# A change to a kernel

A Trainium2 kernel in raw Bass. Each change is traced through the code before it is run; then its result is given, and at the end why.

## The inputs

From the reference program:

~~~python
D_MODEL = 2048
BATCH = 1
SEQ = 256
DEPTH = 2
N_META = 16
CONF_W = 1024
CONF_K = 31
SC_W = 1024
SC_K = 3
AB_SIZES = (CONF_W, CONF_W, SC_W, SC_W, SC_W)
AB_IN = sum(AB_SIZES)
GLA_HEADS = 4
GLA_DK = 128
GLA_DV = 256
GLA_QK = GLA_HEADS * GLA_DK
GLA_V = GLA_HEADS * GLA_DV
GLA_RANK = 16
GLA_GATE_NORM = 16.0
GLA_CHUNK = 64
GLA_SIZES = (GLA_QK, GLA_QK, GLA_V, GLA_V, GLA_RANK)
RW_HEADS = 16
RW_N = 64
RW_W = RW_HEADS * RW_N
RW_DECAY_RANK = 64
RW_A_RANK = 64
RW_G_RANK = 128
RW_SIZES = (RW_W, RW_W, RW_W, RW_DECAY_RANK, RW_A_RANK, RW_G_RANK)
GLA_COLS = sum(GLA_SIZES)
RW_COLS = sum(RW_SIZES)
CD_IN = GLA_COLS + RW_COLS
RW_GN_EPS = 64e-5
D_FF = 5632
FFN_K = 3
EPS = 1e-6
LN_EPS = 1e-5
N_EVEN = (DEPTH + 1) // 2
N_ODD = DEPTH // 2
_first_inputs = first_inputs
_narrow_inputs = first_inputs
DEPTH_2 = 1
BRANCH_WIDTH = 1024
N_BRANCH = 3
A_HEADS = 8
A_KEY = 128
A_VAL = BRANCH_WIDTH // A_HEADS
A_FDIM = A_HEADS * A_KEY
A_CHUNK = 64
B_HEADS = 8
B_CONV = 4
def setup_inputs(seed=0):
    out = dict(first_inputs(seed))
    for name, value in second_inputs(seed + 1).items():
        if name != "x":
            out[name + "_2"] = value
    return out
def setup_inputs(seed=0):
    import zlib
    import numpy as np
    out = dict(_drawn_inputs(seed))
    spreads = {}
    factors = {'ssd_d_2': 64.0}
    for name, (base, spread) in spreads.items():
        noise = np.random.default_rng([zlib.crc32(name.encode()), seed]).standard_normal(out[name].shape)
        drawn = base * np.exp(spread * noise) if base else spread * noise
        out[name] = jnp.asarray(drawn.astype(out[name].dtype))
    for name, factor in factors.items():
        out[name] = (out[name] * factor).astype(out[name].dtype)
    return out
~~~

## The kernel

This version passes the check below. Parts that the changes do not touch are left out, as marked.

~~~python
import numpy as np
import concourse.bass as bass
from concourse import mybir
F32 = mybir.dt.float32
F32R = mybir.dt.float32r
I32 = mybir.dt.int32
ALU = mybir.AluOpType
ACT = mybir.ActivationFunctionType
P = 128
D = 2048
DK = D // P
META, SEQ = 16, 256
T = META + SEQ
TILES = [(0, META), (META, P), (META + P, P)]
CW = 1024 // P
# ... lines 16 to 18 left out
FH = FF // 2
EPS, LN_EPS, GN_EPS = 1e-6, 1e-5, 64e-5
GLA_CHUNK, GLA_H, GLA_SCALE, GLA_NORM = 64, 4, 128.0 ** -0.5, 16.0
RW_CHUNK, RW_N = 32, 64
# ... lines 23 to 25 left out
PART = 8
RING, SLOTS = 8, 4
AHEAD = SLOTS - 1
LEVELS = [1, 2, 4, 8, 16, 32, 64]
VECTORS = [
# ... lines 31 to 38 left out
VOFF, NROWS = {}, 0
for _name, _rows in VECTORS:
    VOFF[_name] = NROWS
    NROWS += _rows
ROW_GROUPS = (NROWS + P - 1) // P
def order(*names):
    return {name: n + 1 for n, name in enumerate(names)}
# ... lines 46 to 53 left out
def plan(a):
# ... lines 55 to 57 left out
    ab, cd, w2 = a["ab_w_in"][0], a["cd_w_in"][0], a["w_in_2"][0]
    ph = {}
    ph["ab_gate"] = Phase(2, tiles(ab, 1024, 4))
    ph["ab_val"] = Phase(2, tiles(ab, 0, 4))
    ph["ab_s"] = Phase(2, tiles(ab, 2048, 4) + tiles(ab, 3072, 4) + tiles(ab, 4096, 4))
    ph["ab_out"] = Phase(4, tiles(a["ab_w_out"][0], 0, 4))
    def ffn(layer):
        for f in range(2):
            up = a["ffn_w_up"][layer]
# ... lines 67 to 69 left out
            half = FH // 2
# ... lines 71 to 78 left out
    ph["gla"] = Phase(6, tiles(cd, 0, 4))
    ph["glr"] = Phase(1, [(DK, META, lambda i: cdv[:, :, GLA_GLR:GLA_COLS])])
    ph["rw"] = Phase(6, tiles(cd, GLA_COLS, 4))
    ph["rw_low"] = Phase(1, tiles(cd, GLA_COLS + 24 * P, 2))
    ph["cd_out"] = Phase(4, tiles(a["cd_w_out"][0], 0, 4))
    ffn(1)
    w2v = w2.rearrange("(k p) n -> p k n", p=P)
    ph["in_a"] = Phase(8, tiles(w2, 0, 4))
# ... lines 87 to 107 left out
def build(nc, a, out, stop=None):
    ph = plan(a)
# ... lines 110 to 122 left out
    x_hi, x_off = place("x_hi", [P, DK, T], F32R)
    x_lo, _ = place("x_lo", [P, DK, T], F32R)
    work2, _ = place("work2", [P, 2 * DK * T], F32, x_off)
    vec, _ = place("vec", [P, NROWS])
    ident, _ = place("ident", [P, P])
# ... lines 128 to 139 left out
    dskip, _ = place("dskip", [P, CW])
# ... lines 141 to 145 left out
    ps = nc.alloc_psum_tensor("ps", [P, 8, 512], F32)
# ... lines 147 to 155 left out
    def col(name, tile=0):
        first = VOFF[name]
        if isinstance(tile, int):
            return vec[:, first + tile:first + tile + 1]
        return vec[:, first:][:, bass.ds(tile, 1)]
    def cols(name, n, tile=0):
        return vec[:, VOFF[name] + tile:VOFF[name] + tile + n]
    sem = nc.alloc_semaphore
    loaded = [sem(f"loaded{r}") for r in range(RING)]
    rounded = sem("rounded")
    split = sem("split")
    multiplied = sem("multiplied")
# ... lines 168 to 174 stand in the diff
    norm_sum, norm_std, norm_xn = sem("norm_sum"), sem("norm_std"), sem("norm_xn")
    hid_tap, hid_silu, hid_made = sem("hid_tap"), sem("hid_silu"), sem("hid_made")
    hid_hi_made, hid_lo_made = sem("hid_hi_made"), sem("hid_lo_made")
    side_in = sem("side_in")
    seg_made = sem("seg_made")
    padded = sem("padded")
    out_turned, out_kept, out_stored = sem("out_turned"), [sem(f"out_kept{b}") for b in range(2)], sem("out_stored")
    gates_made, products_made, tile_summed = sem("gates_made"), sem("products_made"), [sem(f"tile_summed{b}") for b in range(2)]
    def trio(name):
        return sem(f"{name}_vector"), sem(f"{name}_scalar"), sem(f"{name}_tensor")
    def meet(eng, name):
        eng.drain().then_inc(met, 1)
        eng.wait_ge(met, 4 * MEETINGS[name])
# ... lines 188 to 195 stand in the diff
            for v, (u, k0, kt) in enumerate(p.parts):
                j, w, src = p.base + v, p.jobs[u][1], p.jobs[u][2]
                sp.wait_ge(split, i * n + (j + 1))
                settle(sp)
                sp.dma_start(raw[:, j % RING, 0:kt, 0:w], src(i)[:, k0:k0 + kt, :]).then_inc(loaded[j % RING], 16)
# ... lines 201 to 205 left out
    def round_part(act, p, i, v, kt):
        j, n = p.base + v, len(p.parts)
        act.wait_ge(loaded[j % RING], i * (16 * n // RING) + 16 * (j // RING + 1))
        act.wait_ge(multiplied, i * n + (j + 1))
        nc.scalar.activation(w_hi[:, j % SLOTS, 0:kt], raw[:, j % RING, 0:kt], ACT.Copy).then_inc(rounded, 1)
    def split_part(dve, p, i, v, kt):
        j = p.base + v
        dve.wait_ge(rounded, i * len(p.parts) + (j + 1))
        nc.vector.tensor_tensor(w_lo[:, j % SLOTS, 0:kt], raw[:, j % RING, 0:kt],
                                w_hi[:, j % SLOTS, 0:kt].bitcast(F32), ALU.subtract).then_inc(split, 1)
# ... lines 216 to 255 left out
        eng.wait_ge(drained[bank(name, u)], i * (per // 2) + ((first + u) // 2 + 2))
    def phases_out(eng, name):
# ... lines 258 to 268 stand in the diff
                bank_free(pe, name, i, u)
                multiply_job(pe, p, i, u, ps[0:w, bank(name, u), 0:n_cols],
                             lambda k: operand(u, k), kt, w, True, True)
        if p.n == 1:
            body(0)
        else:
            with pe.Fori(0, p.n) as i:
                body(i)
# ... lines 277 to 280 left out
    def keep_results(act, name, to):
        p = ph[name]
        def work(i, u):
            result_ready(act, p, i, u)
            w, dst = p.jobs[u][1], to(i, u)
            nc.scalar.activation(dst, ps[0:w, bank(name, u), 0:dst.shape[-1]], ACT.Copy).then_inc(drained[bank(name, u)], 1)
# ... lines 287 to 302 left out
    sq_made, sq_used, sq_summed = sem("sq_made"), [sem(f"sq_used{b}") for b in range(2)], sem("sq_summed")
    BEHIND = {"ab_out": 0, "down01": 1, "cd_out": 2, "down11": 3, "out": 4}
    def square_tile(act, name, i, u, per, c0):
        act.wait_ge(sq_used[u % 2], i * (per // 2) + (BEHIND[name] * (DK // 2) + u // 2 + 1))
        nc.scalar.activation(sq_tile[:, u % 2, c0:T], tile_of(h, u, i, per)[:, c0:T], ACT.Square).then_inc(sq_made, 1)
    def sum_squares(pool, name, c0):
        pool.wait_ge(norm_sum, (1, 2, 3, 4, 6)[BEHIND[name]])
        nc.gpsimd.memset(sq_sum, 0.0)
        with pool.Fori(0, DK // 2) as i:
            for b in range(2):
                pool.drain()
                pool.wait_ge(sq_made, i * 2 + (BEHIND[name] * DK + b + 1))
                nc.gpsimd.tensor_tensor(sq_sum[:, c0:T], sq_sum[:, c0:T], sq_tile[:, b, c0:T], ALU.add).then_inc(sq_used[b], 1)
        pool.drain().then_inc(sq_summed, 1)
# ... lines 317 to 327 left out
    def norm_scalar(act, n, c0, split_out, behind=None, after=None):
# ... lines 329 to 335 left out
        nc.scalar.activation(ps[:, 3, 0:w], ps[:, 2, 0:w], ACT.Sqrt, bias=eps[:, 0:1], scale=1.0 / D).then_inc(norm_std, 1)
        for g in range(4) if split_out else ():
            t = slice(4 * g, 4 * g + 4)
            act.wait_ge(norm_xn, 4 * n + g + 1)
            nc.scalar.activation(x_hi[:, t, 0:w], xn[:, t, 0:w], ACT.Copy).then_inc(norm_hi[n], 1)
    def norm_vector(dve, n, c0, gain, to=None):
        w = T - c0
        def low(g):
            t = slice(4 * g, 4 * g + 4)
            dve.wait_ge(norm_hi[n], g + 1)
            nc.vector.tensor_tensor(x_lo[:, t, 0:w], xn[:, t, 0:w], x_hi[:, t, 0:w].bitcast(F32), ALU.subtract).then_inc(norm_lo[n], 1)
# ... lines 347 to 366 left out
    def ffn_scalar(act, layer, f):
        name, n0 = f"up{layer}{f}", (2 * layer + f) * FH
        p = ph[name]
        def high(i, s):
            act.wait_ge(hid_made, i * 2 + (n0 + s + 1))
            nc.scalar.activation(tile_of(hid_hi, s, i, 2), f_hid[:, s], ACT.Copy).then_inc(hid_hi_made, 1)
        def work(i, u):
# ... lines 374 to 377 left out
            nc.scalar.activation((f_gate if is_gate else f_val)[:, s], ps[:, bank(name, u), 0:T], ACT.Copy,
                                 scale=ffn_tap(layer, f, 2, is_gate, i, s)).then_inc(hid_tap, 1)
            if not is_gate:
                result_out(act, name, i, u - 1)
                nc.scalar.activation(f_act[:, s], f_gate[:, s], ACT.Silu).then_inc(hid_silu, 1)
# ... lines 383 to 391 left out
    def ffn_vector(dve, layer, f):
        name, n0 = f"up{layer}{f}", (2 * layer + f) * FH
        p = ph[name]
        def low(i, s):
            dve.wait_ge(hid_hi_made, i * 2 + (n0 + s + 1))
            nc.vector.tensor_tensor(tile_of(hid_lo, s, i, 2), f_hid[:, s], tile_of(hid_hi, s, i, 2).bitcast(F32),
                                    ALU.subtract).then_inc(hid_lo_made, 1)
        def work(i, u):
# ... lines 400 to 402 left out
            dst, acc = (f_gate if is_gate else f_val), ps[:, bank(name, u), 0:T]
# ... lines 404 to 421 left out
        def add(i, u):
            if u % 2:
                result_ready(dve, p2, i, u)
                t = tile_of(h, u // 2, i, 2)
# ... lines 426 to 432 stand in the diff
        with pe.Fori(0, p.n) as i:
            for u, (kt, w, _) in enumerate(p.jobs):
# ... lines 435 to 437 left out
                multiply_job(pe, p, i, u, ps[:, bank(name, u // 2), 0:T],
                             lambda k: (hid_hi[:, part * half + k, :], hid_lo[:, part * half + k, :]),
                             kt, w, part == 0, part == 1)
    ab_sig, ab_sb, ab_sc = view(arena, 0, CW, T), view(arena, 2176, CW, T), view(arena, 4352, CW, T)
    ab_conv = view(arena, 6528, CW, T)
    ab_a = view(arena, 8704, CW, T + CONF_K - 1)
# ... lines 444 to 452 stand in the diff
            result_ready(act, p, i, u)
            nc.scalar.activation(tile_of(ab_sig, u, i, 4), ps[:, bank("ab_gate", u), 0:T],
                                 ACT.Sigmoid).then_inc(drained[bank("ab_gate", u)], 1)
        run_phase(act, p, gate, round_part)
        run_phase(act, ph["ab_val"], None, round_part)
        p2 = ph["ab_s"]
        def keep(i, u):
            if u < 8:
                result_ready(act, p2, i, u)
                nc.scalar.activation(tile_of(ab_sb if u < 4 else ab_sc, u % 4, i, 4), ps[:, bank("ab_s", u), 0:T],
                                     ACT.Copy).then_inc(drained[bank("ab_s", u)], 1)
        run_phase(act, p2, keep, round_part)
    def ab_in_vector(dve):
# ... lines 466 to 474 left out
        def conv(i, u):
# ... lines 476 to 481 left out
            src, dst = tile_of(ab_a, tile, i, 4), tile_of(ab_conv, tile, i, 4)
# ... lines 483 to 491 left out
    def ab_in_pool(pool):
        phases_out(pool, "ab_s")
        for tile in (3, 7):
            nc.gpsimd.tensor_copy(ab_conv[:, tile], col("ab_conf_dw_b", tile).to_broadcast([P, T]))
            with pool.Fori(0, CONF_K) as t:
                nc.gpsimd.tensor_tensor(ab_tap, ab_a[:, tile][:, bass.ds(t, T)], col("ab_conf_dw", t * CW + tile).to_broadcast([P, T]), ALU.mult)
                pool.drain()
# ... lines 499 to 504 stand in the diff
                if t == 0:
                    nc.vector.tensor_scalar(dst, ab_s[:, k, 0:T], wt, None, ALU.mult)
                else:
                    nc.vector.scalar_tensor_tensor(out=dst, in0=ab_s[:, k, t:t + T], scalar=wt, in1=dst,
# ... lines 509 to 543 stand in the diff
        mm.then_inc(ab_t, 1)
        pe.wait_ge(ab_act, AB_S["squared"])
# ... lines 546 to 559 left out
    o_gla = view(arena, 16256, CW, T)
# ... lines 561 to 572 left out
    def gla_prepare_vector(dve):
# ... lines 574 to 578 left out
        nc.vector.scalar_tensor_tensor(out=g_x, in0=g_x, scalar=0.0, in1=g_e, op0=ALU.min,
                                       op1=ALU.subtract).then_inc(gla_v, 1)
# ... lines 581 to 601 left out
    def gla_prepare_scalar(act):
# ... lines 603 to 605 left out
        nc.scalar.activation(g_e, g_e, ACT.Exp, scale=-1.0)
        act.drain()
        nc.scalar.activation(g_e, g_e, ACT.Ln, bias=eps[:, 3:4]).then_inc(gla_s, 1)
        act.wait_ge(gla_v, GLA_V["summed"])
        nc.scalar.activation(g_x, g_cum, ACT.Exp, scale=1.0 / GLA_NORM).then_inc(gla_s, 1)
        nc.scalar.activation(g_e, g_cum, ACT.Exp, scale=-1.0 / GLA_NORM).then_inc(gla_s, 1)
# ... lines 612 to 614 left out
        nc.scalar.activation(g_end, g_end, ACT.Exp, scale=1.0 / GLA_NORM).then_inc(gla_s, 1)
        nc.scalar.activation(zg[:, 16:24], zg[:, 16:24], ACT.Silu).then_inc(gla_s, 1)
# ... lines 617 to 655 left out
    def gla_heads_tensor(pe):
        pe.wait_ge(gla_s, GLA_S["gate"])
        with pe.Fori(0, GLA_H) as hd:
# ... lines 659 to 672 left out
            for u in range(2):
                for c, (c0, cn) in enumerate(CHUNK_AT):
                    tt = (c + 1) // 2
                    t0, n = TILES[tt]
# ... lines 677 to 683 left out
    def gla_end_vector(dve):
        dve.wait_ge(gle_s, GLE_S["rstd"])
# ... lines 686 to 698 left out
        nc.scalar.activation(g_x, g_x, ACT.Exp, scale=-0.5).then_inc(gle_s, 1)
# ... lines 700 to 706 left out
    ZW = T + 1
    zr = view(arena, 0, 26, ZW)
    zt = zr[:, :, 1:ZW]
    NP = 2
    NH = 2 * NP
    CH = [(0, META)] + [(META + RW_CHUNK * c, RW_CHUNK) for c in range(SEQ // RW_CHUNK)]
# ... lines 713 to 719 left out
    r_f = r_prev
# ... lines 721 to 727 left out
    r_state = view(work2, 7168, 8, NP, RW_N)
# ... lines 729 to 759 left out
    def rw_vector(dve):
# ... lines 761 to 764 left out
        with dve.Fori(0, 8 // NP) as q:
# ... lines 766 to 816 left out
            for tt, (t0, n) in enumerate(TILES):
# ... lines 818 to 821 left out
                for p_ in range(NP):
                    B, hs = 4 * p_, slice(2 * p_, 2 * p_ + 2)
                    dve.wait_ge(rw_t, TT + RW_T[f"x{tt}{p_}"])
                    src = ps[0:n, B + 2:B + 4, 0:n]
# ... lines 826 to 859 left out
                for p_ in range(NP):
                    B = 4 * p_
# ... lines 862 to 865 left out
                    if n == P:
                        nc.vector.tensor_tensor(r_f[:, p_, t0:t0 + n], r_ar[:, p_, 1, t0:t0 + n], ps[:, B, 0:n], ALU.add)
                        c = 4 * (tt - 1)
                        for hh in range(2):
                            rows = slice(64 * hh, 64 * hh + 64)
# ... lines 871 to 946 left out
    def rw_tensor(pe):
        pe.wait_ge(rws_s, RWS_S["low"])
        with pe.Fori(0, 8 // NP) as q:
# ... lines 950 to 966 left out
            pe.wait_ge(rw_v, V + RW_V["ready"])
# ... lines 968 to 970 left out
            for tt, (t0, n) in enumerate(TILES):
# ... lines 972 to 988 left out
                for p_ in tiles_:
                    B = 4 * p_
# ... lines 991 to 994 left out
                    for hh in range(2):
                        rows, cols_ = slice(64 * hh, 64 * hh + 64), slice(t0, t0 + n)
# ... lines 997 to 1033 left out
                for p_ in tiles_:
                    B = 4 * p_
                    waits(p_, None, "gh")
                    for hh in range(2):
                        hd, rows = 2 * p_ + hh, slice(64 * hh, 64 * hh + 64)
# ... lines 1039 to 1042 left out
                    for c in range(n // step):
                        for hh in range(2):
                            hd, rows = 2 * p_ + hh, slice(64 * hh, 64 * hh + 64)
                            s = slice(c * step, (c + 1) * step)
                            b_end, k_end, v = r_tok[s, p_, 1, rows], r_tok[s, p_, 2, rows], r_tok[s, p_, 3, rows]
                            if n == P:
                                nc.tensor.matmul(ps[rows, B + c, 2 * P:2 * P + RW_N], r_gh[s, hd, 0:RW_N], b_end, start=True, stop=True)
                            added = ps[rows, B + c, 2 * P + RW_N:3 * P]
                            nc.tensor.matmul(added, k_end, v, start=True, stop=False)
                            mm = nc.tensor.matmul(added, b_end, r_gh[s, hd, RW_N:], start=False, stop=True)
                    done(mm)
# ... lines 1054 to 1072 stand in the diff
        y, sq = zt[:, 8:16], view(arena, 7104, CW, T)
        dve.wait_ge(rwf_t, RWF_T["sums"])
# ... lines 1075 to 1077 left out
        dve.wait_ge(rwf_s, RWF_S["rstd"])
# ... lines 1079 to 1086 left out
    def rw_end_scalar(act):
        y, sq = zt[:, 8:16], view(arena, 7104, CW, T)
        act.wait_ge(rwf_v, RWF_V["centred"])
# ... lines 1090 to 1093 left out
        nc.scalar.activation(sq, sq, ACT.Exp, scale=-0.5).then_inc(rwf_s, 1)
    def rw_end_tensor(pe):
        y, sq = zt[:, 8:16], view(arena, 7104, CW, T)
        for k in range(CW):
            mm = nc.tensor.matmul(ps[:, k, 0:T], pair_ones[:], y[:, k], start=True, stop=True)
        mm.then_inc(rwf_t, 1)
        pe.wait_ge(rwf_s, RWF_S["squared"])
# ... lines 1101 to 1115 stand in the diff
        keep_results(act, name, lambda i, u: tile_of(to, c0 + u, i, 4)[:, -S2:])
    def causal_conv(dve, src, dst, weight, bias, tile, step, i, n):
        s, d = tile_of(src, tile, i, step), tile_of(dst, tile, i, step)
        for t in range(CONV_K):
            w = col(weight, i * step + (t * n + tile))
# ... lines 1121 to 1166 left out
    hge_s, hge_t = sem("hge_scalar"), sem("hge_tensor")
# ... lines 1168 to 1170 left out
    def hgrn_vector(dve):
# ... lines 1172 to 1184 left out
        def keep_scores(level):
            for half in range(2):
                dve.wait_ge(hg_t, HG_T[f"x{level}{half}"])
# ... lines 1188 to 1193 left out
        for level, m in enumerate(LEVELS, 1):
            for half in range(2):
                dve.wait_ge(hg_s, HG_S[f"e{level}{half}"])
# ... lines 1197 to 1218 left out
        dve.wait_ge(hge_s, HGE_S["rstd"])
# ... lines 1220 to 1224 left out
    def hgrn_scalar(act):
        done = lambda ins: ins.then_inc(hg_s, 1)
        done(nc.scalar.activation(h_k, h_b, ACT.Sigmoid, scale=-1.0))
        nc.scalar.activation(h_e, h_b, ACT.Abs)
        act.drain()
        nc.scalar.activation(h_e, h_e, ACT.Exp, scale=-1.0)
        act.drain()
        done(nc.scalar.activation(h_e, h_e, ACT.Ln, bias=eps[:, 3:4]))
        for level, m in enumerate(LEVELS, 1):
            for half in range(2):
                act.wait_ge(hg_v, HG_V[f"d{level}{half}"])
# ... lines 1236 to 1242 left out
        with act.Fori(0, NH2 // HB) as g:
            t = g * len(HGH_T)
            act.wait_ge(hgh_t, t + HGH_T["turned"])
            nc.scalar.activation(h_vtok, ps[:, 0:2].rearrange("p a (b c) -> p (a b) c", c=P), ACT.Copy).then_inc(hgh_s, 1)
            act.wait_ge(hgh_t, t + HGH_T["mixed"])
            nc.scalar.activation(h_o[:, bass.ds(g * HB, HB)], ps[:, 4:6].rearrange("p a (b c) -> p (a b) c", c=S2),
                                 ACT.Copy).then_inc(hgh_s, 1)
# ... lines 1250 to 1254 left out
        nc.scalar.activation(h_k, h_k, ACT.Exp, scale=-0.5).then_inc(hge_s, 1)
    def hgrn_tensor(pe):
        for level in range(8):
            for half in range(2):
                if level == 0:
                    pe.wait_ge(hg_s, HG_S["k"])
                else:
                    pe.wait_ge(hg_v, HG_V[f"m{level}{half}"])
# ... lines 1263 to 1324 left out
        nc.scalar.activation(lam, lam, ACT.Exp, scale=-1.0).then_inc(lru_s, 1)
# ... lines 1326 to 1328 left out
        for half, t in enumerate(HALF):
# ... lines 1330 to 1333 left out
        for half, t in enumerate(HALF):
# ... lines 1335 to 1345 left out
        for half, t in enumerate(HALF):
# ... lines 1347 to 1351 left out
        for half, t in enumerate(HALF):
# ... lines 1353 to 1422 left out
    def ssd_in_scalar(act):
        keep_results(act, "dt", lambda i, u: c_dt)
        in_keep(act, "in_xbc", c_pad)
        nc.scalar.activation(c_e, c_dt, ACT.Abs, bias=small[:, 0:1])
        act.drain()
        nc.scalar.activation(c_e, c_e, ACT.Exp, scale=-1.0).then_inc(ssd_s, 1)
        in_keep(act, "in_cz", c_z)
    def ssd_vector(dve):
# ... lines 1431 to 1435 left out
        with dve.Fori(0, GROUPS) as g:
# ... lines 1437 to 1439 left out
            nc.vector.tensor_tensor(c_cb, ps[:, 7, 0:S2].rearrange("p (a b) -> p a b", b=P),
                                    le[:].unsqueeze(1).to_broadcast([P, TOKT, P]), ALU.mult).then_inc(sg_v, 1)
# ... lines 1442 to 1480 left out
        dve.wait_ge(ssd_s, SSD_S["std"])
# ... lines 1482 to 1486 left out
    def ssd_scalar(act):
# ... lines 1488 to 1492 left out
        with act.Fori(0, CW // AT_ONCE) as n:
# ... lines 1494 to 1499 left out
            for e in range(AT_ONCE):
                act.wait_ge(sp_t, t + SP_T[f"state{e}"])
                nc.scalar.activation(c_state[:, e], ps[:, 5, e * P:(e + 1) * P], ACT.Copy).then_inc(sp_s, 1)
# ... lines 1503 to 1506 left out
    def ssd_tensor(pe):
        pe.wait_ge(ssd_s, SSD_S["to_end"])
        for n, src in enumerate((c_cum, c_dt, c_dec)):
# ... lines 1510 to 1514 left out
        with pe.Fori(0, GROUPS) as g:
# ... lines 1516 to 1521 left out
            with pe.Fori(0, PAIRS // AT_ONCE) as r:
# ... lines 1523 to 1536 left out
                for e in range(AT_ONCE):
                    pe.wait_ge(sp_s, s + SP_S[f"state{e}"])
                    for hh in range(2):
                        rows = slice(64 * hh, 64 * hh + 64)
# ... lines 1541 to 1547 left out
        pe.wait_ge(ssd_s, SSD_S["squared"])
        for k in range(CW):
            mm = nc.tensor.matmul(ps[:, k // PAIRS, 0:S2], ones[:], c_sq[:, k], start=(k % PAIRS == 0), stop=(k % PAIRS == PAIRS - 1))
        mm.then_inc(ssd_t, 1)
    branches = view(arena, 12288, 24, S2)
# ... lines 1553 to 1559 stand in the diff
    def cat_vector(dve):
# ... lines 1561 to 1567 stand in the diff
            u, n, is_branch = q // 6, (q % 6) // 2, q % 2
            if q % 6 == 5:
                act.wait_ge(tile_summed[u], i + 2)
                square_tile(act, "out", i, u, 2, META)
# ... lines 1572 to 1577 stand in the diff
        p = ph["out"]
        def work(i, q):
            u, n, is_branch = q // 6, (q % 6) // 2, q % 2
            if is_branch:
# ... lines 1582 to 1589 left out
        run_phase(dve, p, work, split_part, last=True)
    def out_tensor(pe):
        p = ph["out"]
        with pe.Fori(0, p.n) as i:
# ... lines 1594 to 1599 stand in the diff
    x_in, meta_in = view(arena, 0, TOKT, D), arena[0:META, 4096:4096 + D]
    rows_in = view(arena, 6144, ROW_GROUPS, P)
# ... lines 1602 to 1615 stand in the diff
                g, p0 = (first + r) // P, (first + r) % P
# ... lines 1617 to 1645 stand in the diff
            nc.vector.tensor_copy(vec[:, b * 512:b * 512 + n], ps[:, b, 0:n])
        dve.drain()
# ... lines 1648 to 1671 stand in the diff
            pe.wait_ge(norm_xn, 4 * 6 + b % 4 + 1)
            for k in range(4):
                mm = nc.tensor.transpose(ps[:, (b + 4) % 8, k * P:(k + 1) * P], xn[:, k0 + k, j * P:(j + 1) * P], ident[:])
            mm.then_inc(out_turned, 1)
    def end_keep(eng, parity):
        for b in range(parity, 8, 2):
            eng.wait_ge(out_turned, b + 1)
            dst = stage_out[:, b // 4, (b % 4) * 512:(b % 4 + 1) * 512]
            if parity:
                nc.scalar.activation(dst, ps[:, (b + 4) % 8, :], ACT.Copy).then_inc(out_kept[1], 1)
            else:
                nc.vector.tensor_copy(dst, ps[:, (b + 4) % 8, :]).then_inc(out_kept[0], 1)
# ... lines 1684 to 1703 left out
        for t0, step, n in starts:
            nc.gpsimd.memset(seg[:, t0:t0 + (n - 1) * step + 1:step], 0.0)
        pool.drain().then_inc(seg_made, 1)
    def start_pool(pool):
# ... lines 1708 to 1740 left out
        for hh in range(2):
            rows = slice(64 * hh, 64 * hh + 64)
# ... lines 1743 to 1757 left out
    def level_pool(pool):
        scan_starts(pool, 3, [(0, P, TOKT)])
        nc.gpsimd.memset(level_mask, 1.0)
        triangle(pool, level_mask[:, 0], P, 1, 0)
        triangle(pool, level_mask[:, 0], P, -1, 0)
        for level, m in enumerate(LEVELS, 1):
            triangle(pool, level_mask[:, level], 2 * m, 0, 0)
            v = level_mask[:, level].rearrange("p (a b) -> p a b", b=2 * m)
            pool.drain()
            nc.gpsimd.affine_select(out=v, in_=v, pattern=[[2 * m, P // (2 * m)], [0, 2 * m]], compare_op=ALU.is_ge, fill=0.0,
                                    base=m - 1, channel_multiplier=-1)
            pool.drain()
            nc.gpsimd.memset(v[:, :, 0:m], 0.0)
# ... lines 1771 to 1777 left out
    def ssd_pool(pool):
        nc.gpsimd.memset(c_pad[:, :, 0:CONV_K - 1], 0.0).then_inc(padded, 1)
    block = nc.Block()
    with block:
# ... lines 1782 to 1787 left out
        def _(act):
            start_loads(act)
            start_scalar(act)
            meet(act, "setup")
            norm_scalar(act, 0, 0, True)
# ... lines 1793 to 1799 stand in the diff
            for f in range(2):
                ffn_scalar(act, 0, f)
            meet(act, "ffn0")
            norm_scalar(act, 2, 0, True, "down01")
            keep_results(act, "gla", lambda i, u: tile_of(zg, u, i, 4))
# ... lines 1805 to 1810 left out
            keep_results(act, "rw", lambda i, u: tile_of(zt, u, i, 4))
            keep_results(act, "rw_low", lambda i, u: tile_of(zt, 24 + u, i, 4))
            meet(act, "rw_in")
            rw_mix_scalar(act)
            rw_scalar(act)
# ... lines 1816 to 1822 stand in the diff
            for f in range(2):
                ffn_scalar(act, 1, f)
            meet(act, "ffn1")
# ... lines 1826 to 1834 left out
            meet(act, "rglru")
            ssd_in_scalar(act)
            meet(act, "in_c")
# ... lines 1838 to 1844 stand in the diff
            end_keep(act, 1)
        @block.vector
        def _(dve):
            start_vector(dve)
            meet(dve, "setup")
            norm_vector(dve, 0, 0, lambda k: col("norm_mix", k))
# ... lines 1851 to 1857 stand in the diff
            for f in range(2):
                ffn_vector(dve, 0, f)
            meet(dve, "ffn0")
            norm_vector(dve, 2, 0, lambda k: col("norm_mix", DK + k))
# ... lines 1862 to 1867 left out
            meet(dve, "gla")
            rw_in_vector(dve)
            meet(dve, "rw_in")
            rw_vector(dve)
# ... lines 1872 to 1878 stand in the diff
            for f in range(2):
                ffn_vector(dve, 1, f)
            meet(dve, "ffn1")
            norm_vector(dve, 4, META, lambda k: col("norm_final", k), lambda k: h[:, k, META:T])
# ... lines 1883 to 1890 left out
            meet(dve, "rglru")
            ssd_in_vector(dve)
            meet(dve, "in_c")
# ... lines 1894 to 1900 stand in the diff
            end_keep(dve, 0)
        @block.tensor
        def _(pe):
            start_tensor(pe)
# ... lines 1905 to 1915 stand in the diff
                ffn_tensor(pe, 0, f)
# ... lines 1917 to 1923 stand in the diff
            gla_end_tensor(pe)
            meet(pe, "gla")
            for name in ("rw", "rw_low"):
                multiply_phase(pe, name, T)
            meet(pe, "rw_in")
# ... lines 1929 to 1936 stand in the diff
                ffn_tensor(pe, 1, f)
# ... lines 1938 to 1944 stand in the diff
            for name in ("in_bx", "in_bz"):
                multiply_phase(pe, name, S2)
            meet(pe, "in_b")
            lru_tensor(pe)
            meet(pe, "rglru")
            for name in ("dt", "in_xbc", "in_cz"):
                multiply_phase(pe, name, S2)
# ... lines 1952 to 1958 stand in the diff
            end_tensor(pe)
# ... lines 1960 to 1970 stand in the diff
                pool.sem_inc(sq_used[b], 1)
            for name in MEETINGS:
# ... lines 1973 to 1984 left out
~~~

## The check

Each version is built for the chip and then run in the instruction-level simulator with its race detector on. The run must end, and the outputs must be finite and agree with the reference within bounds. A version can fail by a data race, a semaphore race, a deadlock, NaN or inf, wrong values, a read of memory that it has not written, or a refusal by the build. The simulator fills memory that was never written with NaN and refuses most reads of bytes that still belong to an earlier tile.

## Change 1, to the kernel above

~~~diff
--- before.py
+++ after.py
@@ -168,7 +168,7 @@
     drained = [sem(f"drained{b}") for b in range(2)]
     met = sem("met")
     params_in, masks_made = sem("params_in"), sem("masks_made")
-    rows_turned, rows_kept = sem("rows_turned"), sem("rows_kept")
+    rows_turned = sem("rows_turned")
     x_turned, x_kept = sem("x_turned"), [sem(f"x_kept{b}") for b in range(2)]
     norm_sq, norm_hi, norm_lo = ({n: sem(f"norm_{what}{n}") for n in which}
                                  for what, which in (("sq", (0, 4, 5)), ("hi", (0, 1, 2, 3, 5)), ("lo", (0, 1, 2, 3, 5))))
@@ -188,8 +188,8 @@
     passed = sem("passed")
     def settle(eng):
         eng.sem_inc(passed, 1)
-    MEETINGS = order("setup", "ab_in", "ab", "ab_out", "ffn0", "gla_in", "gla", "rw_in", "rw", "cd_cat", "cd_out", "ffn1",
-                     "in_a", "hgrn", "in_b", "rglru", "in_c", "ssd", "cat", "out")
+    MEETINGS = order("setup", "ab_in", "ab_out", "ffn0", "gla_in", "gla", "rw_in", "rw", "cd_out", "ffn1",
+                     "in_a", "hgrn", "in_b", "rglru", "in_c", "ssd", "out")
     def load_phase(sp, p):
         n = len(p.parts)
         def body(i):
@@ -258,11 +258,11 @@
         first = results[name][0]
         for b in range(2):
             eng.wait_ge(drained[b], (first - b + 1) // 2 + 1)
-    def multiply_phase(pe, name, n_cols, norm=None):
+    def multiply_phase(pe, name, n_cols, ready=None):
         p = ph[name]
         def operand(u, k):
-            if norm is not None and u == 0 and k % 4 == 0:
-                pe.wait_ge(norm_lo[norm], k // 4 + 1)
+            if ready is not None and u == 0 and k % 4 == 0:
+                pe.wait_ge(ready, k // 4 + 1)
             return x_hi[:, k, 0:n_cols], x_lo[:, k, 0:n_cols]
         def body(i):
             for u, (kt, w, _) in enumerate(p.jobs):
@@ -426,7 +426,7 @@
                 nc.vector.tensor_tensor(t, ps[:, bank(name2, u // 2), 0:T], t, ALU.add).then_inc(drained[bank(name2, u // 2)], 1)
         run_phase(dve, p2, add, split_part)
     def ffn_tensor(pe, layer, f):
-        multiply_phase(pe, f"up{layer}{f}", T, None if f else 2 * layer + 1)
+        multiply_phase(pe, f"up{layer}{f}", T, None if f else norm_lo[2 * layer + 1])
         name, half = f"down{layer}{f}", FH // 2
         p = ph[name]
         pe.wait_ge(hid_lo_made, (2 * layer + f + 1) * FH)
@@ -444,9 +444,10 @@
     ab_s = view(arena, 11136, CW, T + SC_K - 1)
     ab_tap = arena[:, 13328:13328 + T]
     ab_v, ab_act, ab_t = trio("ab")
-    AB_V = order("s_made", "centred", "normed")
-    AB_S = order("s_hi", "mean", "squared", "std", "a_made", "a_hi")
+    AB_V = order("centred", "s_made", "normed0", "normed1")
+    AB_S = order("mean", "squared", "std", "s_hi", "a_hi0", "a_hi1")
     AB_T = order("sums", "squares")
+    ab_lo = sem("ab_lo")
     def ab_in_scalar(act):
         p = ph["ab_gate"]
         def gate(i, u):
@@ -499,6 +500,9 @@
                 nc.gpsimd.tensor_tensor(ab_conv[:, tile], ab_conv[:, tile], ab_tap, ALU.add)
                 pool.drain()
     def ab_vector(dve):
+        dve.wait_ge(ab_act, AB_S["mean"])
+        mean = ps[:, 4, 0:T].unsqueeze(1).to_broadcast([P, CW, T])
+        nc.vector.tensor_tensor(ab_conv, ab_conv, mean, ALU.subtract).then_inc(ab_v, 1)
         for t in range(SC_K):
             for k in range(CW):
                 wt, dst = col("ab_sc_dw", t * CW + k), ab_sig[:, k]
@@ -509,35 +513,38 @@
                                                    op0=ALU.mult, op1=ALU.add)
             dve.drain()
         nc.vector.tensor_tensor(ab_sb, ab_sb, ab_sig, ALU.mult).then_inc(ab_v, 1)
-        dve.drain()
-        dve.wait_ge(ab_act, AB_S["s_hi"])
-        nc.vector.tensor_tensor(x_lo[:, CW:DK], ab_sb, x_hi[:, CW:DK].bitcast(F32), ALU.subtract)
-        dve.wait_ge(ab_act, AB_S["mean"])
-        mean = ps[:, 4, 0:T].unsqueeze(1).to_broadcast([P, CW, T])
-        nc.vector.tensor_tensor(ab_conv, ab_conv, mean, ALU.subtract).then_inc(ab_v, 1)
         dve.wait_ge(ab_act, AB_S["std"])
         nc.vector.reciprocal(ps[:, 5, 0:T], ps[:, 5, 0:T])
         dve.drain()
-        rstd = ps[:, 5, 0:T].unsqueeze(1).to_broadcast([P, CW, T])
-        nc.vector.tensor_tensor(ab_conv, ab_conv, rstd, ALU.mult).then_inc(ab_v, 1)
-        dve.wait_ge(ab_act, AB_S["a_hi"])
-        nc.vector.tensor_tensor(x_lo[:, 0:CW], ab_conv, x_hi[:, 0:CW].bitcast(F32), ALU.subtract)
+        rstd = ps[:, 5, 0:T].unsqueeze(1).to_broadcast([P, 4, T])
+        for half in range(2):
+            t = slice(4 * half, 4 * half + 4)
+            nc.vector.tensor_tensor(ab_conv[:, t], ab_conv[:, t], rstd, ALU.mult).then_inc(ab_v, 1)
+        for half in range(2):
+            t = slice(4 * half, 4 * half + 4)
+            dve.wait_ge(ab_act, AB_S[f"a_hi{half}"])
+            nc.vector.tensor_tensor(x_lo[:, t], ab_conv[:, t], x_hi[:, t].bitcast(F32), ALU.subtract).then_inc(ab_lo, 1)
+        for half in range(2):
+            t = slice(4 * half, 4 * half + 4)
+            x = slice(CW + 4 * half, CW + 4 * half + 4)
+            nc.vector.tensor_tensor(x_lo[:, x], ab_sb[:, t], x_hi[:, x].bitcast(F32), ALU.subtract).then_inc(ab_lo, 1)
     def ab_scalar(act):
-        act.wait_ge(ab_v, AB_V["s_made"])
-        nc.scalar.activation(x_hi[:, CW:DK], ab_sb, ACT.Copy).then_inc(ab_act, 1)
         act.wait_ge(ab_t, AB_T["sums"])
         nc.scalar.activation(ps[:, 4, 0:T], ps[:, 2, 0:T], ACT.Copy, scale=1.0 / 1024).then_inc(ab_act, 1)
         act.wait_ge(ab_v, AB_V["centred"])
         nc.scalar.activation(ab_sc, ab_conv, ACT.Square).then_inc(ab_act, 1)
         act.wait_ge(ab_t, AB_T["squares"])
         nc.scalar.activation(ps[:, 5, 0:T], ps[:, 3, 0:T], ACT.Sqrt, bias=eps[:, 1:2], scale=1.0 / 1024).then_inc(ab_act, 1)
-        act.wait_ge(ab_v, AB_V["normed"])
-        for k in range(CW):
-            mm = nc.scalar.activation(ab_conv[:, k], ab_conv[:, k], ACT.Silu, scale=col("ab_conf_ln_g", k),
-                                      bias=col("ab_conf_ln_b", k))
-        mm.then_inc(ab_act, 1)
-        act.drain()
-        nc.scalar.activation(x_hi[:, 0:CW], ab_conv, ACT.Copy).then_inc(ab_act, 1)
+        act.wait_ge(ab_v, AB_V["s_made"])
+        nc.scalar.activation(x_hi[:, CW:DK], ab_sb, ACT.Copy).then_inc(ab_act, 1)
+        for half in range(2):
+            act.wait_ge(ab_v, AB_V[f"normed{half}"])
+            for k in range(4 * half, 4 * half + 4):
+                nc.scalar.activation(ab_conv[:, k], ab_conv[:, k], ACT.Silu, scale=col("ab_conf_ln_g", k),
+                                     bias=col("ab_conf_ln_b", k))
+            act.drain()
+            t = slice(4 * half, 4 * half + 4)
+            nc.scalar.activation(x_hi[:, t], ab_conv[:, t], ACT.Copy).then_inc(ab_act, 1)
     def ab_tensor(pe):
         for k in range(CW):
             mm = nc.tensor.matmul(ps[:, 2, 0:T], ones[:], ab_conv[:, k], start=(k == 0), stop=(k == CW - 1))
@@ -1054,19 +1061,22 @@
             for p_ in range(NP):
                 pe.wait_ge(rw_v, V + RW_V[f"fe2{p_}"])
                 pe.wait_ge(rw_s, S + RW_S[f"add2{p_}"])
+            def outputs(c):
+                t0, n = CH[c]
+                for p_ in range(NP):
+                    for hh in range(2):
+                        rows = slice(64 * hh, 64 * hh + 64)
+                        mm = nc.tensor.matmul(ps[rows, 2 + 2 * p_ + hh, t0:t0 + n], r_state[rows, c - 1, p_], r_f[rows, p_, t0:t0 + n], start=True, stop=True)
+                return mm
             for c in range(2, 9):
                 pe.wait_ge(rw_v, V + RW_V[f"s{c - 1}"])
                 for p_ in range(NP):
                     mm = nc.tensor.matmul(ps[:, c % 2, p_ * RW_N:(p_ + 1) * RW_N], r_trans[:, c - 2, p_], r_state[:, c - 2, p_], start=True, stop=True)
                 done(mm)
+                outputs(c - 1)
             pe.wait_ge(rw_v, V + RW_V["s8"])
             settle(pe)
-            for p_ in range(NP):
-                for hh in range(2):
-                    rows = slice(64 * hh, 64 * hh + 64)
-                    for c in range(1, 9):
-                        t0, n = CH[c]
-                        mm = nc.tensor.matmul(ps[rows, 2 + 2 * p_ + hh, t0:t0 + n], r_state[rows, c - 1, p_], r_f[rows, p_, t0:t0 + n], start=True, stop=True)
+            mm = outputs(8)
             done(mm)
             pe.wait_ge(rw_v, V + RW_V["end"])
     def rw_end_vector(dve):
@@ -1101,15 +1111,16 @@
         for k in range(CW):
             mm = nc.tensor.matmul(ps[:, k, 0:T], pair_ones[:], sq[:, k], start=True, stop=True)
         mm.then_inc(rwf_t, 1)
-    cd_s = sem("cd_cat_scalar")
-    CD_S = order("hi")
+    cd_hi, cd_lo = sem("cd_hi"), sem("cd_lo")
+    CD_GROUPS = [o_gla[:, 0:4], o_gla[:, 4:8], zt[:, 8:12], zt[:, 12:16]]
     def cd_cat_vector(dve):
-        dve.wait_ge(cd_s, CD_S["hi"])
-        nc.vector.tensor_tensor(x_lo[:, 0:CW], o_gla, x_hi[:, 0:CW].bitcast(F32), ALU.subtract)
-        nc.vector.tensor_tensor(x_lo[:, CW:DK], zt[:, 8:16], x_hi[:, CW:DK].bitcast(F32), ALU.subtract)
+        for g, src in enumerate(CD_GROUPS):
+            dve.wait_ge(cd_hi, g + 1)
+            x = slice(4 * g, 4 * g + 4)
+            nc.vector.tensor_tensor(x_lo[:, x], src, x_hi[:, x].bitcast(F32), ALU.subtract).then_inc(cd_lo, 1)
     def cd_cat_scalar(act):
-        nc.scalar.activation(x_hi[:, 0:CW], o_gla, ACT.Copy)
-        nc.scalar.activation(x_hi[:, CW:DK], zt[:, 8:16], ACT.Copy).then_inc(cd_s, 1)
+        for g, src in enumerate(CD_GROUPS):
+            nc.scalar.activation(x_hi[:, 4 * g:4 * g + 4], src, ACT.Copy).then_inc(cd_hi, 1)
     S2 = SEQ
     TOKT = S2 // P
     def in_keep(act, name, to, c0=0):
@@ -1553,7 +1564,7 @@
     cat_hi = act_hi[:].rearrange("p (k t) -> p k t", t=S2)
     cat_lo = act_lo[:].rearrange("p (k t) -> p k t", t=S2)
     gate, prod = view(arena, 12288, 2, 3, S2), view(arena, 12288 + 6 * S2, 2, 3, S2)
-    cat_hi_made = sem("cat_hi_made")
+    cat_hi_made, cat_lo_made = sem("cat_hi_made"), sem("cat_lo_made")
     def cat_scalar(act):
         for n in range(3):
             nc.scalar.activation(cat_hi[:, 8 * n:8 * n + 8], branches[:, 8 * n:8 * n + 8], ACT.Copy).then_inc(cat_hi_made, 1)
@@ -1561,7 +1572,7 @@
         for n in range(3):
             dve.wait_ge(cat_hi_made, n + 1)
             t = slice(8 * n, 8 * n + 8)
-            nc.vector.tensor_tensor(cat_lo[:, t], branches[:, t], cat_hi[:, t].bitcast(F32), ALU.subtract)
+            nc.vector.tensor_tensor(cat_lo[:, t], branches[:, t], cat_hi[:, t].bitcast(F32), ALU.subtract).then_inc(cat_lo_made, 1)
     def out_scalar(act):
         p = ph["out"]
         def work(i, q):
@@ -1572,6 +1583,7 @@
             if not is_branch:
                 result_ready(act, p, i, q)
                 act.wait_ge(tile_summed[u], i + 1)
+                act.wait_ge(cat_lo_made, 3)
                 nc.scalar.activation(gate[:, u, n], ps[:, q % 6, 0:S2], ACT.Sigmoid).then_inc(gates_made, 1)
         run_phase(act, p, work, round_part, last=True)
     def out_vector(dve):
@@ -1594,6 +1606,8 @@
             for q, (kt, w, _) in enumerate(p.jobs):
                 u, n, is_branch = q // 6, (q % 6) // 2, q % 2
                 pe.wait_ge(products_made if is_branch else gates_made, i * 6 + (3 * u + n + 1))
+                if is_branch:
+                    pe.wait_ge(cat_lo_made, n + 1)
                 operand = (cat_hi, cat_lo, 8 * n) if is_branch else (x_hi, x_lo, 0)
                 multiply_job(pe, p, i, q, ps[:, q % 6, 0:S2],
                              lambda k: (operand[0][:, operand[2] + k, 0:S2], operand[1][:, operand[2] + k, 0:S2]), kt, w, True, True)
@@ -1602,14 +1616,18 @@
     d_row = arena[0:1, 8000:8016]
     stage_out = view(arena, 6144, TOKT, D)
     d_turned, start_v, a_exp = sem("d_turned"), sem("start_vector"), sem("a_exp")
-    PARAM_DMAS = 5 + sum((VOFF[name] + n - 1) // P - VOFF[name] // P + 1 for name, n in VECTORS)
+    input_in = sem("input_in")
+    PARAM_DMAS = 3 + sum((VOFF[name] + n - 1) // P - VOFF[name] // P + 1 for name, n in VECTORS)
     def flat_rows(ap):
         names = "abcd"[:len(ap.shape)]
         flat = ap.rearrange(f"{' '.join(names)} -> ({' '.join(names)})") if len(ap.shape) > 1 else ap
         return flat.rearrange("(k p) -> k p", p=P)
     def start_loads(act):
-        def load(dst, src):
-            act.dma_start(dst, src).then_inc(params_in, 16)
+        def load(dst, src, arrived=params_in):
+            act.dma_start(dst, src).then_inc(arrived, 16)
+        load(meta_in, a["meta"], input_in)
+        for j in range(TOKT):
+            load(x_in[:, j], a["x"][0, j * P:(j + 1) * P, :], input_in)
         for name, n in VECTORS:
             src, first, r = flat_rows(a[name]), VOFF[name], 0
             while r < n:
@@ -1617,29 +1635,32 @@
                 m = min(n - r, P - p0)
                 load(rows_in[p0:p0 + m, g], src[r:r + m])
                 r += m
-        load(x_in, a["x"][0].rearrange("(j p) d -> p j d", p=P))
-        load(meta_in, a["meta"])
         load(small[:, 0:1], a["ssd_dt_bias_2"].rearrange("a n -> n a"))
         load(small[:, 1:2], a["ssd_a_log_2"].rearrange("a n -> n a"))
         load(d_row, a["ssd_d_2"])
     def start_tensor(pe):
         pe.wait_ge(masks_made, 1)
+        pe.wait_ge(input_in, 16 * (1 + TOKT))
+        for k in range(DK):
+            if k >= 4:
+                pe.wait_ge(x_kept[k % 2], (k - 4) // 2 + 1)
+            c = slice(k * P, (k + 1) * P)
+            nc.tensor.transpose(ps[:, 4 + k % 4, 0:META], meta_in[:, c], ident[0:META, 0:META])
+            for j in range(TOKT):
+                mm = nc.tensor.transpose(ps[:, 4 + k % 4, META + j * P:META + (j + 1) * P], x_in[:, j, c], ident[:])
+            mm.then_inc(x_turned, 1)
         pe.wait_ge(params_in, 16 * PARAM_DMAS)
         for g in range(ROW_GROUPS):
             n = min(P, NROWS - g * P)
             mm = nc.tensor.transpose(ps[:, g // 4, (g % 4) * P:(g % 4) * P + n], rows_in[0:n, g], ident[0:n, 0:n])
         mm.then_inc(rows_turned, 1)
         nc.tensor.matmul(ps[:, 3, 0:16], ones[0:1, :], d_row, start=True, stop=True).then_inc(d_turned, 1)
-        pe.wait_ge(rows_kept, 1)
-        for k in range(DK):
-            if k >= 8:
-                pe.wait_ge(x_kept[k % 2], (k - 8) // 2 + 1)
-            c = slice(k * P, (k + 1) * P)
-            nc.tensor.transpose(ps[:, k % 8, 0:META], meta_in[:, c], ident[0:META, 0:META])
-            for j in range(TOKT):
-                mm = nc.tensor.transpose(ps[:, k % 8, META + j * P:META + (j + 1) * P], x_in[:, j, c], ident[:])
-            mm.then_inc(x_turned, 1)
     def start_vector(dve):
+        for k in range(0, DK, 2):
+            dve.wait_ge(x_turned, k + 1)
+            nc.vector.tensor_copy(h[:, k], ps[:, 4 + k % 4, 0:T]).then_inc(x_kept[0], 1)
+        for v in range(AHEAD):
+            split_part(dve, ph["ab_gate"], 0, v, PART)
         dve.wait_ge(rows_turned, 1)
         for b in range((ROW_GROUPS + 3) // 4):
             n = min(512, NROWS - b * 512)
@@ -1648,24 +1669,18 @@
         dve.wait_ge(d_turned, 1)
         for hh in range(2):
             rows = slice(64 * hh, 64 * hh + 64)
-            mm = nc.vector.tensor_copy(dskip[rows, :], ps[rows, 3, hh:16:2])
-        mm.then_inc(rows_kept, 1)
+            nc.vector.tensor_copy(dskip[rows, :], ps[rows, 3, hh:16:2])
         nc.vector.tensor_scalar(omka[:], cols("cd_rw_ka", CW), -1.0, 1.0, ALU.mult, ALU.add)
-        for k in range(0, DK, 2):
-            dve.wait_ge(x_turned, k + 1)
-            nc.vector.tensor_copy(h[:, k], ps[:, k % 8, 0:T]).then_inc(x_kept[0], 1)
         dve.wait_ge(a_exp, 1)
         nc.vector.tensor_scalar(small[:, 2:3], small[:, 3:4], -1.0, None, ALU.mult)
+    def start_scalar(act):
+        for k in range(1, DK, 2):
+            act.wait_ge(x_turned, k + 1)
+            nc.scalar.activation(h[:, k], ps[:, 4 + k % 4, 0:T], ACT.Copy).then_inc(x_kept[1], 1)
         for v in range(AHEAD):
-            split_part(dve, ph["ab_gate"], 0, v, PART)
-    def start_scalar(act):
+            round_part(act, ph["ab_gate"], 0, v, PART)
         act.wait_ge(params_in, 16 * PARAM_DMAS)
         nc.scalar.activation(small[:, 3:4], small[:, 1:2], ACT.Exp).then_inc(a_exp, 1)
-        for k in range(1, DK, 2):
-            act.wait_ge(x_turned, k + 1)
-            nc.scalar.activation(h[:, k], ps[:, k % 8, 0:T], ACT.Copy).then_inc(x_kept[1], 1)
-        for v in range(AHEAD):
-            round_part(act, ph["ab_gate"], 0, v, PART)
     def end_tensor(pe):
         for b in range(8):
             j, k0 = b // 4, 4 * (b % 4)
@@ -1793,7 +1808,6 @@
             ab_in_scalar(act)
             meet(act, "ab_in")
             ab_scalar(act)
-            meet(act, "ab")
             square_residual(act, "ab_out")
             meet(act, "ab_out")
             norm_scalar(act, 1, 0, True, "ab_out")
@@ -1816,7 +1830,6 @@
             rw_end_scalar(act)
             meet(act, "rw")
             cd_cat_scalar(act)
-            meet(act, "cd_cat")
             square_residual(act, "cd_out")
             meet(act, "cd_out")
             norm_scalar(act, 3, 0, True, "cd_out")
@@ -1838,7 +1851,6 @@
             ssd_scalar(act)
             meet(act, "ssd")
             cat_scalar(act)
-            meet(act, "cat")
             out_scalar(act)
             meet(act, "out")
             norm_scalar(act, 6, META, False, "out")
@@ -1851,7 +1863,6 @@
             ab_in_vector(dve)
             meet(dve, "ab_in")
             ab_vector(dve)
-            meet(dve, "ab")
             add_residual(dve, "ab_out")
             meet(dve, "ab_out")
             norm_vector(dve, 1, 0, lambda k: col("norm_ffn", k))
@@ -1872,7 +1883,6 @@
             rw_end_vector(dve)
             meet(dve, "rw")
             cd_cat_vector(dve)
-            meet(dve, "cd_cat")
             add_residual(dve, "cd_out")
             meet(dve, "cd_out")
             norm_vector(dve, 3, 0, lambda k: col("norm_ffn", DK + k))
@@ -1894,7 +1904,6 @@
             ssd_vector(dve)
             meet(dve, "ssd")
             cat_vector(dve)
-            meet(dve, "cat")
             out_vector(dve)
             meet(dve, "out")
             norm_vector(dve, 6, META, lambda k: col("final_norm_w_2", k), lambda k: xn[:, k, 0:S2])
@@ -1905,11 +1914,10 @@
             meet(pe, "setup")
             norm_tensor(pe, 0, 0)
             for name in ("ab_gate", "ab_val", "ab_s"):
-                multiply_phase(pe, name, T, 0 if name == "ab_gate" else None)
+                multiply_phase(pe, name, T, norm_lo[0] if name == "ab_gate" else None)
             meet(pe, "ab_in")
             ab_tensor(pe)
-            meet(pe, "ab")
-            multiply_phase(pe, "ab_out", T)
+            multiply_phase(pe, "ab_out", T, ab_lo)
             meet(pe, "ab_out")
             norm_tensor(pe, 1, 0, "ab_out")
             for f in range(2):
@@ -1917,7 +1925,7 @@
             meet(pe, "ffn0")
             norm_tensor(pe, 2, 0, "down01")
             for name in ("gla", "glr"):
-                multiply_phase(pe, name, T, 2 if name == "gla" else None)
+                multiply_phase(pe, name, T, norm_lo[2] if name == "gla" else None)
             meet(pe, "gla_in")
             gla_prepare_tensor(pe)
             gla_heads_tensor(pe)
@@ -1929,8 +1937,7 @@
             rw_tensor(pe)
             rw_end_tensor(pe)
             meet(pe, "rw")
-            meet(pe, "cd_cat")
-            multiply_phase(pe, "cd_out", T)
+            multiply_phase(pe, "cd_out", T, cd_lo)
             meet(pe, "cd_out")
             norm_tensor(pe, 3, 0, "cd_out")
             for f in range(2):
@@ -1938,7 +1945,7 @@
             meet(pe, "ffn1")
             norm_tensor(pe, 4, META, "down11")
             norm_tensor(pe, 5, META)
-            multiply_phase(pe, "in_a", S2, 5)
+            multiply_phase(pe, "in_a", S2, norm_lo[5])
             meet(pe, "in_a")
             hgrn_tensor(pe)
             meet(pe, "hgrn")
@@ -1952,7 +1959,6 @@
             meet(pe, "in_c")
             ssd_tensor(pe)
             meet(pe, "ssd")
-            meet(pe, "cat")
             out_tensor(pe)
             meet(pe, "out")
             norm_tensor(pe, 6, META, "out")
@@ -1960,11 +1966,12 @@
         @block.gpsimd
         def _(pool):
             behind = {
-                "setup": lambda: ab_in_pool(pool), "ab": lambda: sum_squares(pool, "ab_out", 0),
+                "setup": lambda: ab_in_pool(pool), "ab_in": lambda: sum_squares(pool, "ab_out", 0),
                 "ab_out": lambda: sum_squares(pool, "down01", 0), "ffn0": lambda: gla_pool(pool), "gla": lambda: rw_pool(pool),
-                "rw": lambda: level_pool(pool), "cd_cat": lambda: sum_squares(pool, "cd_out", 0),
+                "rw": lambda: (sum_squares(pool, "cd_out", 0), level_pool(pool)),
                 "cd_out": lambda: sum_squares(pool, "down11", META), "ffn1": lambda: hgrn_pool(pool), "hgrn": lambda: lru_pool(pool),
-                "rglru": lambda: ssd_pool(pool), "cat": lambda: sum_squares(pool, "out", META),
+                "rglru": lambda: ssd_pool(pool),
+                "ssd": lambda: (pool.wait_ge(cat_lo_made, 3), sum_squares(pool, "out", META)),
             }
             start_pool(pool)
             for b in range(2):
~~~

### Trace

1. Hunks in order.
- `rows_kept` goes. MEETINGS loses "ab", "cd_cat" and "cat".
- `multiply_phase` takes a semaphore `ready`; callers pass `norm_lo[...]`, `ab_lo` or `cd_lo`.
- ab_*: AB_V and AB_S are reordered, `ab_conv` is handled in halves, and `x_lo` is published in four groups through `ab_lo`. Banks 2 to 5 are used.
- rw_tensor: `outputs(c)` is interleaved with the state chain, in banks 2 to 5 beside banks 0 and 1.
- cd_cat: four groups, `cd_hi` and `cd_lo`.
- cat/out: `cat_lo_made` is added, with waits on ACT, PE and Pool.
- Start: `input_in`, two x DMAs, x transposes first in banks 4 to 7, parameter transposes afterwards.
- Pool: `sum_squares` starts at "ab_in", "rw" and "ssd"; `level_pool` moves behind the second of these.

2. Start counts. `load(meta_in, ..., input_in)` plus `TOKT` = 2 loads give 3 DMAs, or 48; PE waits `16 * (1 + TOKT)` = 48. The former constant 5 counted x, meta, two `small` and `d_row`; 3 remain. Each wait takes the full total, since, by the Trainium skill's DMA page, DMAs in flight on one semaphore can fill each other's partial counts. `x_in` covers arena 0 to 4096, `meta_in` 4096 to 6144, `rows_in` starts at 6144: disjoint.

3. Start banks. k=0..3 write banks 4..7 freely. k=4 waits `x_kept[0]` ≥ 1, the copy of k=0 out of bank 4. k=5 waits `x_kept[1]` ≥ 1, that of k=1. k=9 waits `x_kept[1]` ≥ 3, copies 1, 3, 5; bank 5 was last used by k=5. k=15 waits (11)//2+1 = 6, copies 1..11; bank 7 was last used by k=11. Correct. May the row transposes collide with the last copies? They use bank `g // 4`, and d uses bank 3. Twelve row groups fit in banks 0 to 2, under the d slot that already stood at 3, so neither touches 4 to 7. With `rows_kept` gone nothing in start reuses banks 0 to 3, and the next PE user is past "setup", where DVE has drained.

4. Start deadlock? DVE now splits before `rows_turned`. `split_part` waits `rounded`, and ACT rounds before its `params_in` wait. PE reaches the rows after x, needing `x_kept`. All DMAs were issued by ACT in `start_loads` before it waits. `round_part` needs `multiplied` ≥ 1..3, an initial credit whose line is left out; the earlier version also consumed it before "setup". No cycle appears.

5. ab counts. DVE increments: centred 1, s_made 2, normed0 3, normed1 4. ACT: mean 1, squared 2, std 3, s_hi 4, a_hi0 5, a_hi1 6. Both match the new orders. Cycle test: PE sums, ACT mean, DVE centred, ACT squared, PE squares, ACT std; DVE computes s_made without further waits, then std; ACT s_hi waits 2; normed0/1; a_hi0/1; x_lo. It runs through.

6. ab hazards. The normalisation reads `ab_conv` written by the centring; the conv's `dve.drain()` calls and the one after reciprocal lie between. `ab_sb` is written before that last drain and read for x_lo after it. Square now writes `ab_sc` (4352 to 6528) while DVE convolves; DVE reads `ab_s` (11136 on) and `ab_sig` (0 to 2176), writes `ab_sig` and `ab_sb` (to 4352). Disjoint. Silu and Copy are separated by `act.drain()`. Bank 4 is read by DVE before centred; bank 5 is handed from ACT to DVE by std. The halves' multiply has one PSUM input, legal on VectorE.

7. Does PE start ab_out too soon? `operand` waits `ready` ≥ k//4+1 at u=0. `ab_lo` 1..4 publish x 0:4, 4:8, 8:12, 12:16, in that order. Each x_lo follows its x_hi: groups 2 and 3 need s_hi=4, covered by the earlier wait for 6. Output banks are the two `drained` banks 0 and 1, while DVE may still be reading bank 5: separate. u>0 jobs follow in PE order. The body of `multiply_job` is left out, but the norm waits use the same lambda.

8. ab_out tail. ACT enters `square_residual` before DVE has finished x_lo. A square reads an h tile that DVE adds after `ab_vector` in its own order, so `sq_tile` is not filled early provided the square waits for the add; that line is left out. Pool's `memset(sq_sum)` now runs during ab and cd_cat. The placement of `sq_sum` is left out. It also serves "down01", whose memset lands in or before the ffn phase, so it lies outside the ffn buffers.

9. rw: c=2 waits s1, computes trans into bank 0, signals, then outputs(1) reads `r_state[:, 0]`, already required by trans. c=5 waits s4 and outputs(4) reads index 3. Last, c=8: s7, outputs(7), index 6; then s8, outputs(8), index 7. `r_f` is finished by the fe2 waits. `done` still fires seven times in the loop and once at the end, so counts hold. Banks 2+2p+hh give hh=0 and hh=1 separate banks, so the two row tiles never share one. All are single start/stop matmuls with disjoint columns, so cleared written-bits harm nothing.

10. Could DVE or ACT be using banks 2 to 5 during the chain? PE's chain writes banks 0 and 1, and the products of tile 2 are released by fe2 and add2. The vector lines of the chain are left out; printed waits give no reader of 2 to 5 after those releases. Open, not a finding.

11. cd_cat: ACT writes x_hi after the "rw" meeting, so rw's work2 readers are done. `cd_hi` g+1 precedes each x_lo, `cd_lo` matches k//4+1. `level_pool` now follows the squares and ends before Pool's next meeting "cd_out"; level masks belong to hgrn, later.

12. cat: `gate` (12288 to 13824) and `prod` (to 15360) overlay `branches` (12288 to 18432). ACT writes gate after `cat_lo_made` ≥ 3; DVE writes prod after `cat_hi_made` 3, which ends ACT's reads, and after a wait on `gates_made`, which ACT raises only after `cat_lo_made` ≥ 3, so its own reads are finished too. PE branch jobs wait n+1, covering cat_lo and, through it, cat_hi. DVE's cat_vector waits only on ACT's cat_scalar, so the added waits close no cycle. Pool waits 3 before its memset, which guards any overlap of `sq_sum` with branches.

13. Meetings: all four engines drop the same three names, and Pool iterates MEETINGS, so `4 * MEETINGS[name]` stays consistent. "ab_in", "rw" and "ssd" remain as keys.

14. No printed line gives a fault. The riskiest new access is the early `outputs(c)` writes to banks 2 to 5, closed as far as printed by the fe2/add2 waits; next is the early `sq_sum` memset during cd_cat, whose address is left out. Either would be a data race. The forecast is a pass.

Verdict before the run: it passes the check (chance of passing: 75 in 100).

### Result

The version passed the check.

## Why change 1 passed

A near version failed with a data race:

~~~text
RaceCondition: Single-core race (core 0)
WRITE(arena_73) without proper synchronization with prior op READ(arena_73) which is Activation instruction #2102, but this WRITE is only synchronized with Activation instructions through #2100.
Prior Instruction I-4793 : ACT Activation out=[dt.float32r@act_hi_74_set+2048:[[6144, 128], [1, 2048]]] in=[dt.float32@arena_73_set+14336:[[18432, 128], [1, 2048]], 0, 1, 0] func=ActivationFunctionType.Copy  update:S[cat_hi_made]++1
Current Instruction I-18095 :  PL Memset wait:S[norm_sum]>=6 out=[dt.float32@arena_73_set+15944:[[18432, 128], [1, 272]]] mode=Const constant=0 
~~~

From that version to this one:

~~~diff
--- before.py
+++ after.py
@@ -1971,5 +1971,6 @@
                 "rw": lambda: (sum_squares(pool, "cd_out", 0), level_pool(pool)),
                 "cd_out": lambda: sum_squares(pool, "down11", META), "ffn1": lambda: hgrn_pool(pool), "hgrn": lambda: lru_pool(pool),
-                "rglru": lambda: ssd_pool(pool), "ssd": lambda: sum_squares(pool, "out", META),
+                "rglru": lambda: ssd_pool(pool),
+                "ssd": lambda: (pool.wait_ge(cat_lo_made, 3), sum_squares(pool, "out", META)),
             }
             start_pool(pool)
~~~

Removing the "cat" meeting is the riskiest edit. `branches` occupies arena words 12288 to 18432. The near version's message puts the memset at 15944 to 16216. It names the ACT read from 14336, 2048 long, ending at 16384: group n=1 of `cat_scalar`. After the "ssd" meeting Pool waited only `norm_sum` ≥ 6, and the message has the memset synchronized with ACT only through #2100, while the read is #2102. The earlier code held `sum_squares` behind the "cat" meeting.

Here the Pool entry begins with `pool.wait_ge(cat_lo_made, 3)`. DVE raises `cat_lo_made` on its own subtract, after `dve.wait_ge(cat_hi_made, n + 1)`. So 3 means that all three ACT copies and all three DVE reads of `branches` are finished. The two versions differ only in that wait, so it is what orders the memset.

The other overlays are held likewise. ACT waits `act.wait_ge(cat_lo_made, 3)` before `gate`, at 12288 to 13824. DVE writes `prod`, to 15360, after its own waits on `cat_hi_made` and after a wait on `gates_made`, which ACT raises only after `cat_lo_made` ≥ 3. The rule, from the message, is that a write over a tile must be ordered after every earlier read of it.

The trace in hindsight. The forecast was right. Step 12 decided it: its "guards any overlap of `sq_sum` with branches" is the ordering whose absence the near version shows. Two remarks are inexact without touching the verdict. Step 4's "All DMAs were issued by ACT" holds only for the input and parameter loads, since `load_phase` issues the weights that `round_part` waits for with `sp.dma_start`. Step 7's "DVE may still be reading bank 5" cannot occur, since the first `ab_lo` increment follows both multiplies that read that bank in DVE order. Step 14 ranked other accesses as riskiest. Its doubt about `sq_sum` during cd_cat closes by address: 15944 to 16216 misses `o_gla` (16256 on) and `zt` (below 7098). The same address misses the printed ab buffers, which end at 13600, so step 8's doubt about the memset closes too. Steps 8 and 10 rested on left-out lines. The pass reports no race on banks 2 to 5 in the simulator; the chip was not run. Step 3's "Twelve row groups" is a guess, since `VECTORS` is left out. Step 4's initial credit is also unseen.

To carry over. When an all-engine meeting is replaced by per-group semaphores, list every engine that writes memory overlaid on the meeting's buffers, including a helper engine's scratch memset, and check that its own wait covers all earlier readers.
